# A change to a kernel

A Trainium2 kernel in raw Bass. Each change is traced through the code before it is run; then its result is given, and at the end why.

## The inputs

From the reference program:

~~~python
D_MODEL = 1024
BATCH = 1
SEQ = 512
DEPTH = 1
DEC_BATCH = 8
DEC_SEQ = 16
PAST_LEN = 256
CHUNK = 64
D_MIX = D_MODEL
D_CONV = D_MIX // 2
CONV_W = 3
N_HEADS = 8
HEAD_DIM = (D_MIX - D_CONV) // N_HEADS
N_KV_HEADS = 2
GROUP = N_HEADS // N_KV_HEADS
ROT_DIM = HEAD_DIM // 4
ROPE_THETA = 500000.0
N_IDX_HEADS = 8
IDX_DIM = 64
IDX_ROT_DIM = IDX_DIM // 4
TOP_K = 256
Q_BLOCK = 128
D_FF = 2816
EPS = 1e-6
SPLITS = (D_CONV, D_CONV, D_CONV,
          N_HEADS * HEAD_DIM, N_KV_HEADS * HEAD_DIM, N_KV_HEADS * HEAD_DIM,
          N_IDX_HEADS * IDX_DIM, IDX_DIM, N_IDX_HEADS)
D_IN = sum(SPLITS)
SPLIT_POINTS = tuple(int(s) for s in np.cumsum(SPLITS)[:-1])
kernel_name = 'hybrid_conv_dsa_macaron_stream_step'
_drawn_inputs = setup_inputs
def setup_inputs(seed: int = 0) -> dict:
    key = jax.random.key(seed)
    ks = jax.random.split(key, 24)
    f32 = jnp.float32
    nrm = lambda k, shape, s: jax.random.normal(k, shape, f32) * s
    gain = lambda k, n: 1.0 + nrm(k, (DEPTH, n), 0.02)
    return {
        'x_prompt': nrm(ks[0], (BATCH, SEQ, D_MODEL), 1.0),
        'x_sample': nrm(ks[1], (DEC_BATCH, DEC_SEQ, D_MODEL), 1.0),
        'cache_k': nrm(ks[2], (DEPTH, DEC_BATCH, PAST_LEN, N_KV_HEADS, HEAD_DIM), 1.0),
        'cache_v': nrm(ks[3], (DEPTH, DEC_BATCH, PAST_LEN, N_KV_HEADS, HEAD_DIM), 1.0),
        'cache_idx_k': nrm(ks[4], (DEPTH, DEC_BATCH, PAST_LEN, IDX_DIM), 1.0),
        'state_conv': nrm(ks[5], (DEPTH, DEC_BATCH, CONV_W - 1, D_CONV), 0.5),
        'ffn1_norm': gain(ks[6], D_MODEL),
        'ffn1_w_gate': nrm(ks[7], (DEPTH, D_MODEL, D_FF), D_MODEL ** -0.5),
        'ffn1_w_up': nrm(ks[8], (DEPTH, D_MODEL, D_FF), D_MODEL ** -0.5),
        'ffn1_w_down': nrm(ks[9], (DEPTH, D_FF, D_MODEL), D_FF ** -0.5),
        'mix_norm': gain(ks[10], D_MODEL),
        'w_in': nrm(ks[11], (DEPTH, D_MODEL, D_IN), D_MODEL ** -0.5),
        'conv_w': nrm(ks[12], (DEPTH, CONV_W, D_CONV), CONV_W ** -0.5),
        'q_norm': gain(ks[13], HEAD_DIM),
        'k_norm': gain(ks[14], HEAD_DIM),
        'idx_k_norm': gain(ks[15], IDX_DIM),
        'w_out': nrm(ks[16], (DEPTH, D_MIX, D_MODEL), D_MIX ** -0.5),
        'ffn2_norm': gain(ks[17], D_MODEL),
        'ffn2_w_gate': nrm(ks[18], (DEPTH, D_MODEL, D_FF), D_MODEL ** -0.5),
        'ffn2_w_up': nrm(ks[19], (DEPTH, D_MODEL, D_FF), D_MODEL ** -0.5),
        'ffn2_w_down': nrm(ks[20], (DEPTH, D_FF, D_MODEL), D_FF ** -0.5),
    }
def setup_inputs(seed=0):
    import zlib
    import numpy as np
    out = dict(_drawn_inputs(seed))
    spreads = {}
    factors = {'ffn1_norm': 3.549,
     'q_norm': 25.371,
     'k_norm': 8.607,
     'idx_k_norm': 3.037,
     'ffn2_norm': 8.0}
    for name, (base, spread) in spreads.items():
        noise = np.random.default_rng([zlib.crc32(name.encode()), seed]).standard_normal(out[name].shape)
        drawn = base * np.exp(spread * noise) if base else spread * noise
        out[name] = __import__('jax').numpy.asarray(drawn.astype(out[name].dtype))
    for name, factor in factors.items():
        out[name] = (out[name] * factor).astype(out[name].dtype)
    return out
~~~

## The kernel

This version passes the check below. Parts that the changes do not touch are left out, as marked.

~~~python
from contextlib import ExitStack
import numpy as np
import concourse.bass as bass
from concourse import mybir
F32 = mybir.dt.float32
F32R = mybir.dt.float32r
BF16 = mybir.dt.bfloat16
ALU = mybir.AluOpType
ACT = mybir.ActivationFunctionType
AX = mybir.AxisListType
P = 128
D = 1024
# ... lines 13 to 15 left out
SEQ, NB, NT, PAST = 512, 8, 16, 256
TOK = SEQ + NB * NT
# ... lines 18 to 26 left out
SD = PAST + P
# ... lines 28 to 35 left out
SETS = 2 * PAIRS
TAIL = 16
REST_ORDER = ((0, 1, 2), (2, 0, 1))
REST, DSETS = 6, 8
DN = REST + DSETS
ALL_SETS = SETS + DSETS
# ... lines 42 to 51 left out
NPROJ, NOUT = 12, 8
def trunk(nc, xt, gu1, dn1, gu2, dn2, wtok, wconv, wout, small, gains, kcache, vcache, ikcache,
          conv_past, tables, bf_tables, x_keep, y_out, k_out, v_out, ik_out, conv_out):
    with ExitStack() as ctx:
        def sb(name, shape, dt=F32):
            return ctx.enter_context(nc.sbuf_tensor(name, shape, dt))
        def sem(name):
            return ctx.enter_context(nc.semaphore(name))
# ... lines 60 to 62 left out
        x = sb("x", [P, C, TOK])
        with ExitStack() as operands_scope:
            xh = operands_scope.enter_context(nc.sbuf_tensor("xh", [P, C, TOK], F32R))
            xl = operands_scope.enter_context(nc.sbuf_tensor("xl", [P, C, TOK], F32R))
            ht = operands_scope.enter_context(nc.sbuf_tensor("ht", [P, 6 * TOK], F32R))
        hid = sb("hid", [P, NF * TOK])
        raw = sb("raw", [P, 2, 2048])
        wh = sb("wh", [P, 2, 2048], F32R)
        wl = sb("wl", [P, 2, 2048], F32R)
        rbc = sb("rbc", [P, TOK])
        sq_pair = sb("sq_pair", [P, 2 * TOK])
# ... lines 74 to 79 stand in the diff
        qgain = sb("qgain", [P, 1])
        gn = sb("gn", [P, 3, HD])
        tab = sb("tab", [P, 128 + 40 + 40 + 16 + 240 + 8 + 128])
        bft = sb("bft", [P, 9, P], BF16)
        cpast = sb("cpast", [P, 4, NB, 2])
        cstate = sb("cstate", [P, 4, NB + 1, 2])
# ... lines 86 to 114 left out
        zkv = sb("zkv", [P, TT, 256])
        zki = sb("zki", [P, TT, P])
        zwi = sb("zwi", [P, TT, 8])
        qit_k = sb("qit_k", [P, 4 * TOK])
        q_all = sb("q_all", [P, NG * TOK])
        kt = sb("kt", [P, TOK])
        kit = sb("kit", [P, TOK])
        ikc_v = sb("ikc_v", [P, 2048])
        score = sb("score", [P, 256 + 384 + 512 + SD + PAD])
        mask = sb("mask", [P, 128 + 256 + 384 + 512 + SD], BF16)
        rp = sb("rp", [P, 2, 512])
        conv_b0 = sb("conv_b", [P, TOK])
        conv_v, conv_b = (conv_v0, sqacc), (conv_b0, sq)
        conv_u = sb("conv_u", [P, 2 + SEQ + NB * (NT + 2)])
        conv_o = sb("conv_o", [P, 4, TOK])
        stat = sb("stat", [P, 3 * 40])
        head_ss = sb("head_ss", [P, 55])
        head_rs = sb("head_rs", [P, 55])
        wcols = sb("wcols", [P, NB])
        wfold = sb("wfold", [P, P])
        top8 = sb("top8", [P, 8])
        qit = qit_k[:, 0:4 * SEQ].rearrange("p (j t) -> p j t", j=4)
        qit_s = qit_k[:, 4 * SEQ:].rearrange("p (b j t) -> p j b t", b=NB, j=4)
        qt = q_all[:, 0:4 * SEQ].rearrange("p (j t) -> p j t", j=4)
        qt_s = q_all[:, 4 * SEQ:].rearrange("p (b j t) -> p j b t", b=NB, j=4)
        kct = qit_k[:, 0:2048].rearrange("p (b s) -> p b s", b=NB)
# ... lines 141 to 146 left out
        width = {0: 128, 1: 256, 2: 384, 3: 512, 4: SD}
# ... lines 148 to 201 left out
        proj_job = sem("proj_job")
# ... lines 203 to 229 left out
        exp_ready = sem("exp_ready")
        inverse_ready = sem("inverse_ready")
        p_ready = sem("p_ready")
        p_sample_ready = sem("p_sample_ready")
# ... lines 234 to 241 left out
        WITHOUT_PART = (12, 20, 28, 36)
        DOT_TILES = (3, 2)
        ATT_TILES = (3, 4, 2, 1, 0)
        ITEMS = [(t, n) for t in ATT_TILES for n in range(8)]
# ... lines 246 to 250 left out
        for b in range(NB):
# ... lines 252 to 257 left out
        for n, item in enumerate(ITEMS):
            place(("logit", n), 4 + n % 2)
            place(("turn", n), 6)
# ... lines 261 to 269 stand in the diff
        def item_of(job):
            return next(n for n in range(len(ITEMS)) if jobs_by(n) > job)
        PROJ_SPLITS = {0: U_CONV + 5, item_of(9): U_OUT}
# ... lines 273 to 283 stand in the diff
            a, b = X_PARTS[i]
            eng.dma_start(x[:, a:b, :], xt[:, a:b, :]).then_inc(x_in[i], 16)
# ... lines 286 to 305 left out
        def wait_bank_read(eng, job):
            b, k = bank_use[job]
            eng.wait_ge(bank_free[b], k + 1)
        def bank(job):
            return bank_use[job][0]
        def wait_unit_used(eng, U):
# ... lines 312 to 315 left out
            elif U < U_OUT:
                eng.wait_ge(proj_job, 2 * (U - U_CONV) + 2)
            else:
                eng.wait_ge(proj_job, NPROJ + 4 * (U - U_OUT) + 4)
        def turned_bank(t):
            if t == 4:
                return ps[:, 7, :].rearrange("p (b g t) -> p b g t", b=NB, g=NG)
            return ps[:, 7, :].rearrange("p (g t) -> p g t", g=NG)
        def weights(n):
            return (rp[:, 0, :], rp[:, 1, :], zq[:, 2, :], score[:, score_at[3]:score_at[3] + 512])[n % 4]
        def turned(n):
            m = ITEMS[n][1]
            return wt_pair[m % 2][:, m // 2 % 2, :]
        def nth_of_kind(n):
            return sum((t == 4) == (ITEMS[n][0] == 4) for t, m in ITEMS[:n])
        def attended(buf, t):
            if t == 4:
                return buf[:, 4:8, SEQ:TOK].rearrange("p g (b t) -> p b g t", b=NB)
            return buf[:, 4:8, t * P:(t + 1) * P]
        def operand(i, part, phase=0):
# ... lines 336 to 340 left out
            block = (xh, xl)[phase - 1]
            if i == 4:
                return quart_r[:, :, :] if part else block[:, 0:4, HALF:TOK]
# ... lines 344 to 389 left out
        block = ctx.enter_context(nc.Block())
        @block.sync
        def _(sp):
# ... lines 393 to 396 left out
            def ffn(k, gu, dn, kept):
# ... lines 398 to 413 left out
                else:
                    for s in range(2):
                        load(base + s, s, gu[s], 2048)
                    for c in range(C):
                        sp.wait_ge(proj_evac, NPROJ + NOUT + c + 1)
# ... lines 419 to 467 left out
        def _(pe):
# ... lines 469 to 623 left out
            def ffn(k):
# ... lines 625 to 627 left out
                else:
                    pe.wait_ge(lo_ready, base + 1)
                    for part, (cs, m) in enumerate((cs, m) for cs in (range(0, 4), range(4, 8)) for m in range(2)):
                        if cs[0] == 0:
                            pe.wait_ge(proj_evac, NPROJ + 2 * NOUT - 1 + m)
# ... lines 633 to 638 left out
                            mm = glu_part(0, m, c)
                            if part == 2 and c == 5:
                                column_sums(stage)
# ... lines 642 to 648 stand in the diff
                    glu_part(1, 0, c)
                pe.wait_ge(lo_ready, base + 2)
# ... lines 651 to 701 left out
            def dots_pair(t, j):
                for h in (2 * j, 2 * j + 1):
                    wait_bank_free(pe, ("dot", t, h))
                for h in (2 * j, 2 * j + 1):
                    job, r = ("dot", t, h), HD * (h % 2)
                    pe.matmul(ps[:, bank(job), 0:width[t]], qit[r:r + HD, j, t * P:(t + 1) * P],
                              kit[r:r + HD, 0:width[t]], start=True, stop=True)\
                        .then_inc(bank_full[bank(job)], 1)
            def dots_sample(b):
                job = ("dot", 4, b)
                wait_bank_free(pe, job)
                for r in (0, HD):
                    q = qit_k[r:r + HD, 4 * SEQ + b * HD:4 * SEQ + (b + 1) * HD]
                    pe.matmul(ps[r:r + HD, bank(job), 0:PAST], q, ikct[r:r + HD, b, :], start=True, stop=True)
                    mm = pe.matmul(ps[r:r + HD, bank(job), PAST:SD], q, kit[r:r + HD, SEQ:TOK],
                                   start=True, stop=True)
                mm.then_inc(bank_full[bank(job)], 1)
# ... lines 719 to 728 left out
            def proj_part(b, c):
# ... lines 730 to 745 left out
                if last:
                    mm.then_inc(proj_job, 1)
# ... lines 748 to 763 left out
            def logits_pair(n):
                t, m = ITEMS[n]
                for k in (n, n + 1):
                    wait_bank_free(pe, ("logit", k))
                for k in (n, n + 1):
                    r = HD * (k % 2)
                    pe.matmul(ps[:, bank(("logit", k)), 0:width[t]], qt[r:r + HD, m // 2, t * P:(t + 1) * P],
                              kt[r:r + HD, 0:width[t]], start=True, stop=True)\
                        .then_inc(bank_full[bank(("logit", k))], 1)
            def logits(n):
                if n >= len(ITEMS):
                    return
                if ITEMS[n][0] == 4:
                    logits_sample(n)
                elif n % 2 == 0:
                    logits_pair(n)
            def turn_weights(n):
                pe.wait_ge(p_sample_ready if ITEMS[n][0] == 4 else p_ready, nth_of_kind(n) + 1)
# ... lines 782 to 795 left out
            def weigh_four_heads(n):
                t, m = ITEMS[n]
# ... lines 798 to 800 left out
                blocks, cols = width[t] // P, 256 * (m // 4)
# ... lines 802 to 837 left out
            pe.matmul(ps[:, 6, 0:NB], wfold[:, :], same_b, start=True, stop=True).then_inc(bank_full[6], 1)
# ... lines 839 to 850 left out
                    tok_part(2, 1, 1 + n // 2, i)
            proj(0)
# ... lines 853 to 861 stand in the diff
                dots_pair(1, j)
                proj_part(2, 2 * j)
# ... lines 864 to 882 left out
            logits(0)
            proj(7)
            def filler(i):
# ... lines 886 to 888 left out
                    proj_part(8 + i // 8, i % 8)
                else:
# ... lines 891 to 898 stand in the diff
                    weigh_sample_values(n)
                elif n % 4 == 3:
                    weigh_four_heads(n)
            for i in range(parts_by(len(ITEMS) - 1), 64):
                filler(i)
            wait_bank_read(pe, ("pv", ATT_TILES[-1]))
            for b in range(NPROJ + NOUT, NPROJ + 2 * NOUT):
                proj(b)
            ffn(1)
        @block.scalar
        def _(act):
# ... lines 910 to 934 left out
            def ffn(k):
# ... lines 936 to 941 left out
                for c in range(C):
                    if k == 0:
                        act.wait_ge(x_in[x_part(c)], 16)
                    else:
                        act.wait_ge(proj_evac, NPROJ + NOUT + c + 1)
                        if c >= 4:
                            act.wait_ge(proj_job, NPROJ + 2 * NOUT)
# ... lines 949 to 1050 left out
                def down_period(q):
                    g, ahead = ALL_SETS * k + SETS + q, q + 1 < DSETS
# ... lines 1053 to 1161 left out
            def turned_out(job, dst, n, scale=1.0):
# ... lines 1163 to 1166 left out
                elif len(dst.shape) == 4:
                    src = src.rearrange("p (j b t) -> p j b t", j=n, b=NB)
                copy(dst, src, scale=scale).then_inc(bank_free[bank(job)], 1)
            def relu_out(t, h, n):
# ... lines 1171 to 1174 left out
                nc.scalar.activation(rp[:, n % 2, 0:width[t]], ps[:, bank(job), 0:width[t]], ACT.Relu)\
                    .then_inc(bank_free[bank(job)], 1)
            def exp_out(n):
                t, m = ITEMS[n]
                job = ("logit", n)
                out = weights(n)[:, 0:width[t]]
                low, total = stat[:, n:n + 1], stat[:, 40 + n:41 + n]
                if t == 4:
                    act.wait_ge(max_ready, nth_of_kind(n) + 1)
                    if n >= 4:
                        wait_bank_full(act, ("turn", n - 4))
                    nc.scalar.activation(out, ps[:, bank(job), 0:width[t]], ACT.Exp, bias=low, scale=-1.0,
                                         accum_out=total).then_inc(bank_free[bank(job)], 1)
                else:
                    wait_bank_read(act, job)
# ... lines 1190 to 1196 stand in the diff
                t, m = ITEMS[n]
                job = ("turn", n)
# ... lines 1199 to 1203 left out
                copy(turned(n)[:, 0:width[t]], ps[:, 6, 0:width[t]]).then_inc(bank_free[6], 1)
            def conv_hi(i):
                act.wait_ge(conv_done, i + 1)
                copy(xh[:, i, :], conv_o[:, i, :]).then_inc(cvh_ready, 1)
# ... lines 1208 to 1264 left out
            exp_out(0)
            normalise(0)
            exp_out(1)
# ... lines 1268 to 1293 stand in the diff
            act.wait_ge(kv_stored, 64)
            ffn(1)
        @block.vector
        def _(dve):
            chained = [0]
            def link(ins):
                chained[0] += 1
                ins.then_inc(dchain, 1)
                dve.wait_ge(dchain, chained[0])
# ... lines 1303 to 1308 left out
            def quarter_lo_of(U, q):
                dve.wait_ge(*((quarter_hi, quarters_before(U) + q + 1) if q < 3 else (hi_ready, U + 1)))
                ins = dve.tensor_tensor(quarter(wl, U, q), quarter(raw, U, q),
                                        quarter(wh, U, q).bitcast(F32), ALU.subtract)
                ins.then_inc(quarter_lo if q < 3 else lo_ready, 1)
            def operand_lo(stage, c):
                dve.wait_ge(xh_ready, C * stage + c + 1)
                dve.scalar_tensor_tensor(out=xl[:, c, :], in0=x[:, c, :], scalar=gain(stage, c),
                                         in1=xh[:, c, :].bitcast(F32), op0=ALU.mult, op1=ALU.subtract)\
# ... lines 1318 to 1324 left out
            def mean_squares(stage):
                dve.wait_ge(colsum_done, stage + 1)
                dve.tensor_scalar(var[:, :], ps[:, 7, 0:TT], 1.0 / D, EPS, ALU.mult, ALU.add)\
                    .then_inc(var_ready, 1)
            def diagonals(stage):
# ... lines 1330 to 1332 left out
                dve.tensor_tensor(sq[:, :].rearrange("p (t m) -> p t m", t=TT),
                                  ident.unsqueeze(1).broadcast_to([P, TT, P]),
                                  rstd[:, :].unsqueeze(2).broadcast_to([P, TT, P]), ALU.mult)\
# ... lines 1336 to 1340 left out
            def add_residual(c, b, scale):
                dve.scalar_tensor_tensor(out=halves(x[:, c, :]), in0=both(b), scalar=scale,
                                         in1=halves(x[:, c, :]), op0=ALU.mult, op1=ALU.add)\
                    .then_inc(rest_added, 1)
            def ffn(k):
# ... lines 1346 to 1376 left out
                def plain_out(u, s):
# ... lines 1378 to 1381 left out
                    dve.tensor_tensor(halves(hid[:, (TAIL + u) * TOK:(TAIL + u + 1) * TOK]), both(4 * s),
                                      halves(rbc[:, :]), ALU.mult).then_inc(glu_g_ready, 1)
                    dve.tensor_tensor(halves(glu_u[:, :]), both(4 * s + 2), halves(rbc[:, :]), ALU.mult)\
                        .then_inc(glu_free, 1)
                def plain_hid(u):
                    e, h = PLAIN * k + u, hid[:, (TAIL + u) * TOK:(TAIL + u + 1) * TOK]
                    dve.wait_ge(tanh_ready, e + 1)
                    dve.scalar_tensor_tensor(out=h, in0=glu_t[:, :], scalar=1.0, in1=h,
                                             op0=ALU.add, op1=ALU.mult).then_inc(glu_m_ready, 1)
                    dve.wait_ge(glu_free, e + 1)
                    dve.wait_ge(glu_m_ready, e + 1)
                    dve.tensor_tensor(h, h, glu_u[:, :], ALU.mult).then_inc(hid_ready, 1)
                def normalised(c):
                    dve.scalar_tensor_tensor(out=x[:, c, :], in0=x[:, c, :], scalar=gain(2 * k, c), in1=rbc[:, :],
                                             op0=ALU.mult, op1=ALU.mult).then_inc(xn_ready, 1)
# ... lines 1397 to 1427 left out
                def hid_at(block, i):
                    return hid[:, bass.ds(block * TOK + (0, TOK + HALF, HALF, TOK)[i], HALF)]
                def out_of(p, slot, i, block):
                    g = ALL_SETS * k + 2 * p + slot
                    dve.wait_ge(prod_done, 6 * g + (2, 5, 6)[i])
                    dve.wait_ge(snap_ready, 3 * g + (1, 3, 2)[i])
                    if slot:
                        dve.wait_ge(gated, 4 * (PAIRS * k + p) + i + 1)
                    dve.tensor_tensor(quart[:, i, :] if slot else hid_at(block, i),
                                      ps[:, 4 * slot + (1, 0, 2)[i], 0:HALF], snap[:, (0, 2, 1)[i], :], ALU.add)\
                        .then_inc(out_ready, 1)
                def gate_or_mul(p, slot, i, block):
                    g, h = ALL_SETS * k + 2 * p + slot, hid_at(block, i)
# ... lines 1441 to 1445 left out
                    if slot == 0:
                        dve.wait_ge(quart_tanh, 4 * (PAIRS * k + p) + i + 1)
                        dve.scalar_tensor_tensor(out=h, in0=quart[:, i, :], scalar=1.0,
                                                 in1=fourth if i == 3 else h, op0=ALU.add, op1=ALU.mult)\
                            .then_inc(gated, 1)
                    else:
                        dve.wait_ge(gated, 4 * (PAIRS * k + p) + i + 1)
                        dve.tensor_tensor(h, fourth if i == 3 else quart[:, i, :], h, ALU.mult)\
                            .then_inc(pair_hid, 1)
                def period(p, slot, block, ahead=True, early=False, second=False):
                    np_, ns = (p, 1) if slot == 0 else (p + 1, 0)
                    if ahead and not early:
                        set_sums(np_, ns)
                    out_of(p, slot, 0, block)
                    if early:
                        out_of(p, slot, 1, block)
                    if ahead:
# ... lines 1463 to 1465 left out
                    if ahead:
                        set_last_sum(np_, ns)
# ... lines 1468 to 1478 stand in the diff
                        out_of(p, slot, 1, block)
                    if not early:
                        out_of(p, slot, 2, block)
                    gate_or_mul(p, slot, 1, block)
                    if ahead:
# ... lines 1484 to 1491 stand in the diff
                        split_lo(base + GU + 2, 1, 1024)
                def rest_lo(n):
# ... lines 1494 to 1500 left out
                def down_set_lo(q, part):
                    g, slot = ALL_SETS * k + SETS + q, q % 2
                    if part == 3:
                        dve.wait_ge(hi_ready, base + GU + REST + q + 1)
                    else:
                        dve.wait_ge(set_hi, 3 * g + part + 1)
                    dve.tensor_tensor(ring(wl_flat, part), set_source(slot, part),
                                      ring(wh_flat, part).bitcast(F32), ALU.subtract)\
                        .then_inc(lo_ready if part == 3 else set_lo, 1)
# ... lines 1510 to 1519 left out
                def down_last_sum(q):
                    g, a = ALL_SETS * k + SETS + q, raw[:, q % 2, Q4:2 * Q4]
                    dve.wait_ge(set_lo, 3 * g + 1)
                    dve.wait_ge(sum_ready, 4 * g + 3)
                    dve.tensor_tensor(a, a, sums[:, 0:Q4], ALU.subtract).then_inc(sum_ready, 1)
# ... lines 1525 to 1532 left out
                def add_snap(q, i):
                    dve.wait_ge(snap_ready, 3 * (ALL_SETS * k + SETS + q) + (1, 3, 2)[i])
                    wait_x_added(q)
                    dve.scalar_tensor_tensor(out=x_part_of(q, i), in0=snap[:, (0, 2, 1)[i], :], scalar=0.25,
                                             in1=x_part_of(q, i), op0=ALU.mult, op1=ALU.add)\
                        .then_inc(snap_added, 1)
                def add_bank(q, i):
# ... lines 1540 to 1546 left out
                    dve.scalar_tensor_tensor(out=x_part_of(q, i), in0=ps[:, 4 * (q % 2) + (1, 0, 2, 0)[i], 0:HALF],
                                             scalar=0.25, in1=x_part_of(q, i), op0=ALU.mult, op1=ALU.add)\
                        .then_inc(set_added if i == 3 else out_ready, 1)
                def down_period(q):
                    ahead = q + 1 < DSETS
                    if q == 4:
                        hid_operand_lo(2, 5)
                    elif ahead:
                        down_sums(q + 1)
                    add_snap(q, 0)
                    add_bank(q, 0)
                    if q == 4:
# ... lines 1559 to 1565 stand in the diff
                        dve.wait_ge(xt_ready, 12 * k + 10)
                        dve.wait_ge(xo_lo, operand_no(k, 2, 0))
                        token_sum(H_SOURCE[2][2], hid_quadrant(2, 1, 1), H_SOURCE[2][3])
                    if q == 3:
                        hid_operand_lo(2, 1)
# ... lines 1571 to 1576 stand in the diff
                        down_last_sum(q + 1)
                    if q == 0:
                        hid_operand_lo(2, 4)
                    if q == 3:
                        hid_operand_lo(2, 2)
                    if ahead:
                        down_set_lo(q + 1, 1)
# ... lines 1584 to 1597 left out
                    if ahead:
                        down_set_lo(q + 1, 2)
                    add_bank(q, 3)
                    if ahead:
                        down_set_lo(q + 1, 3)
# ... lines 1603 to 1611 left out
                plain_hid(0)
# ... lines 1613 to 1617 left out
                plain_hid(1)
# ... lines 1619 to 1637 left out
                plain_hid(2)
# ... lines 1639 to 1642 left out
                operand_rest(6)
                period(0, 0, pair_block(0), early=True)
                period(0, 1, pair_block(0), second=True)
# ... lines 1646 to 1651 stand in the diff
                    dve.wait_ge(x_back[half], 64 * (k + 1))
                    if j < 3:
                        dve.wait_ge(down_done, 3 * (2 * k + half) + j + 1)
# ... lines 1655 to 1683 left out
                down_set_lo(0, 0)
                down_last_sum(0)
                down_set_lo(0, 1)
                add_rest(1, 0)
                add_rest(1, 1)
                down_set_lo(0, 2)
                add_rest(1, 2)
                add_rest(1, 3)
                down_set_lo(0, 3)
                for q in range(DSETS):
                    down_period(q)
            def rotate(z, n, ready):
# ... lines 1696 to 1699 left out
                dve.tensor_tensor(a, x1, cos, ALU.mult)
                dve.tensor_tensor(b, x2, sin, ALU.mult)
                dve.tensor_tensor(c, x1, sin, ALU.mult)
                link(dve.tensor_tensor(d, x2, cos, ALU.mult))
                dve.tensor_tensor(x1, a, b, ALU.subtract)
                ins = dve.tensor_tensor(x2, c, d, ALU.add)
                if ready is None:
                    link(ins)
                else:
                    ins.then_inc(ready, 1)
            def squares_of(z, n, at, t0, tn):
                s = sq[:, 0:tn * n * HD].rearrange("p (t n d) -> p t n d", t=tn, n=n)
                link(dve.tensor_tensor(s, z[:, t0:t0 + tn], z[:, t0:t0 + tn], ALU.mult))
# ... lines 1713 to 1719 left out
            def mean_of_squares(n, at, ss_ready):
                ss = head_ss[:, at:at + TT * n]
                dve.tensor_scalar(ss, ss, 1.0 / HD, EPS, ALU.mult, ALU.add).then_inc(ss_ready, 1)
# ... lines 1723 to 1730 left out
            def add_head(t, h):
# ... lines 1732 to 1737 left out
                else:
                    dve.wait_ge(relu_used, n)
                    ins = dve.scalar_tensor_tensor(out=s, in0=r, scalar=w, in1=s, op0=ALU.mult, op1=ALU.add)
# ... lines 1741 to 1753 left out
            def proj_out(b):
                dve.wait_ge(proj_job, b + 1)
# ... lines 1756 to 1777 left out
            def conv_lo(i):
                dve.wait_ge(cvh_ready, i + 1)
                dve.tensor_tensor(xl[:, i, :], conv_o[:, i, :], xh[:, i, :].bitcast(F32), ALU.subtract)\
                    .then_inc(cvl_ready, 1)
            def masked_min(n):
                t, m = ITEMS[n]
                job = ("logit", n)
                low, negated = stat[:, n:n + 1], ps[:, bank(job), 0:width[t]]
                wait_bank_full(dve, job)
                if t == 4:
                    dve.tensor_reduce(low, negated, AX.X, ALU.min).then_inc(max_ready, 1)
                    return
                if t:
                    dve.wait_ge(mask_ready, ATT_TILES.index(t) + 1)
                if n >= 4:
                    wait_bank_full(dve, ("turn", n - 4))
                dve.tensor_tensor_reduce(weights(n)[:, 0:width[t]], negated, masks[t], 1.0, BIG,
                                         ALU.add, ALU.min, low).then_inc(bank_free[bank(job)], 1)
            def inverse_total(n):
                dve.wait_ge(exp_ready, nth_of_kind(n) + 1)
                dve.reciprocal(stat[:, 80 + n:81 + n], stat[:, 40 + n:41 + n]).then_inc(inverse_ready, 1)
            def normalise(n):
                t, m = ITEMS[n]
                job = ("logit", n)
                wait_bank_read(dve, job)
                link(dve.reciprocal(stat[:, 80 + n:81 + n], stat[:, 40 + n:41 + n]))
                dve.tensor_scalar(weights(n)[:, 0:width[t]], weights(n)[:, 0:width[t]], stat[:, 80 + n:81 + n],
                                  None, ALU.mult).then_inc(p_sample_ready, 1)
# ... lines 1806 to 1840 left out
            dve.tensor_copy(wcols[:, :], ps[:, 6, 0:NB]).then_inc(bank_free[6], 1)
# ... lines 1842 to 1854 left out
            def weigh_sample(b):
# ... lines 1856 to 1862 left out
                dve.tensor_scalar(rp[:, b % 2, 0:SD], ps[:, bank(job), 0:SD], 0.0, wcols[:, b:b + 1],
                                  ALU.max, ALU.mult).then_inc(bank_free[bank(job)], 1)
            for b in range(NB):
# ... lines 1866 to 1902 left out
            proj_out(6)
            masked_min(0)
# ... lines 1905 to 1922 stand in the diff
                    mixer_lo(PROJ_SPLITS[n])
                if n in QUARTERS:
# ... lines 1925 to 1933 stand in the diff
                proj_out(b)
                if b == NPROJ + NOUT:
                    mixer_lo(U_OUT + 3)
                if b == NPROJ + NOUT + 3:
                    mixer_lo(U_FFN2)
                if b >= NPROJ + NOUT + 4:
                    operand_lo(2, b - (NPROJ + NOUT + 4))
                    if b > NPROJ + NOUT + 4:
                        add_squares(2, b - (NPROJ + NOUT + 4))
            ffn(1)
        @block.gpsimd
        def _(pool):
            chained = [0]
            def link(ins):
                chained[0] += 1
                ins.then_inc(pchain, 1)
                pool.wait_ge(pchain, chained[0])
            def root(out, in_):
                return pool.tensor_tensor(out, in_, half_pow[:, 0:in_.shape[1]], ALU.pow)
            def norm_factors(stage):
                pool.wait_ge(var_ready, stage + 1)
# ... lines 1955 to 1960 stand in the diff
            norm_factors(1)
            pool.wait_ge(set_added, DSETS)
            pool.memset(scores[4][:, SD:SD + PAD], -NEVER).then_inc(score_fill, 1)
            link(pool.memset(conv_u[:, 0:2], 0.0))
            link(pool.memset(masks[0], 0.0))
# ... lines 1966 to 1969 left out
            u_samples = conv_u[:, 2 + SEQ:].rearrange("p (b t) -> p b t", b=NB)
            samples = lambda ap: ap.rearrange("p (b t) -> p b t", b=NB)
            def conv(i):
                v, b = conv_v[i % 2], conv_b[i % 2]
                link(pool.tensor_copy(u_samples[:, :, 0:2], cpast[:, i, :, :]))
                pool.wait_ge(proj_evac, 3 * i + 2)
                pool.tensor_tensor(conv_u[:, 2:2 + SEQ], v[:, 0:SEQ], rbc[:, 0:SEQ], ALU.mult)
                link(pool.tensor_tensor(u_samples[:, :, 2:], samples(v[:, SEQ:TOK]),
                                        samples(rbc[:, SEQ:TOK]), ALU.mult))
                pool.tensor_copy(cstate[:, i, 0, :], conv_u[:, SEQ:SEQ + 2])
                pool.tensor_copy(cstate[:, i, 1:, :], u_samples[:, :, NT:])
                for j in range(3):
                    dst = conv_o[:, i, :] if j == 0 else v[:, :]
                    pool.tensor_scalar(dst[:, 0:SEQ], conv_u[:, j:j + SEQ], conv_w(i, j), 1.0, ALU.mult,
                                       ALU.mult)
                    link(pool.tensor_scalar(samples(dst[:, SEQ:TOK]), u_samples[:, :, j:j + NT],
                                            conv_w(i, j), 1.0, ALU.mult, ALU.mult))
                    if j:
                        link(pool.tensor_tensor(conv_o[:, i, :], conv_o[:, i, :], v[:, :], ALU.add))
                pool.wait_ge(proj_evac, 3 * i + 3)
                pool.tensor_tensor(conv_o[:, i, :], conv_o[:, i, :], b[:, :], ALU.mult)\
                    .then_inc(conv_done, 1)
# ... lines 1992 to 1997 stand in the diff
    inv = np.float32(500000.0) ** (-np.arange(ROT, dtype=np.float32) * np.float32(2.0 / (2 * ROT)))
    ang = pos[:, None] * inv[None, :].astype(np.float32)
    lay = lambda a: a.astype(np.float32).reshape(TT, P, ROT).transpose(1, 0, 2).reshape(P, TT * ROT)
    return lay(np.cos(ang)), lay(np.sin(ang))
def tables():
# ... lines 2003 to 2007 left out
    same_b = (p[:, None] // NT == np.arange(NB)[None, :]).astype(np.float32)
# ... lines 2009 to 2013 left out
def bf_tables():
    p = np.arange(P)
    expand = (p[:, None, None] // NT == np.arange(NB)[None, :, None]) & (
        p[:, None, None] % NT == p[None, None, :] % NT)
    return np.concatenate([expand, np.eye(P, dtype=bool)[:, None, :]], axis=1).astype(mybir.dt.np(BF16))
def lay_out(i):
    a = {k: np.asarray(v) for k, v in i.items()}
    x_all = np.concatenate([a["x_prompt"].reshape(SEQ, D), a["x_sample"].reshape(NB * NT, D)])
# ... lines 2022 to 2088 left out
~~~

## The check

Each version is built for the chip and then run in the instruction-level simulator with its race detector on. The run must end, and the outputs must be finite and agree with the reference within bounds. A version can fail by a data race, a semaphore race, a deadlock, NaN or inf, wrong values, a read of memory that it has not written, or a refusal by the build. The simulator fills memory that was never written with NaN and refuses most reads of bytes that still belong to an earlier tile.

## Change 1, to the kernel above

~~~diff
--- before.py
+++ after.py
@@ -74,6 +74,7 @@
         sqacc, sq = sq_pair[:, 0:TOK], sq_pair[:, TOK:2 * TOK]
         ones = sb("ones", [P, P])
         half_pow = sb("half_pow", [P, 40])
+        minus_one = sb("minus_one", [P, 1])
         var = sb("var", [P, TT])
         rstd = sb("rstd", [P, TT])
         sm = sb("sm", [P, 39])
@@ -261,9 +262,9 @@
             if item[1] == 7:
                 place(("pv", item[0]), 7)
         def parts_by(n):
-            if n < 10:
-                return min(4 * (n + 1), 32)
-            return 32 + n - 9 - sum(m <= n for m in WITHOUT_PART)
+            if n < 8:
+                return 4 * (n + 1)
+            return 32 + n - 8 - sum(m <= n for m in WITHOUT_PART)
         def jobs_by(n):
             parts = parts_by(n)
             return 8 + parts // 8 if parts <= 32 else 12 + (parts - 32) // 4
@@ -273,11 +274,14 @@
         QUARTERS = {14 + q: (U_OUT + 1, q) for q in range(4)}
         QUARTERS |= {item_of(15) + 1 + n: (U_OUT + 2, q) for q, n in enumerate((0, 1, 2, 6))}
         CONV_QUARTERS = (0, 1, 3, 5)
+        GPSIMD_FROM = 12
+        def issued_by(n):
+            return min(n + 3 if n < 15 else 19 if n == 15 else n + 5, len(ITEMS))
         TOK_OUTS = (2, 4, 6, 7)
         ROUNDS = {4: {0: 1, 1: 2, 2: 2, 3: 1, 4: 2, 5: 1},
                   2: {5: 1, 6: 2, 7: 1, 10: 1, 11: 1, 12: 1, 13: 1},
-                  1: {n: 1 for n in (0, 1, 2, 3, 4, 5, 6, 7, 14, 15, 16, 17, 18, 19, 20, 21)}}
-        CONV_SPLITS = {8: (0, 1), 9: (2, 3)}
+                  1: {n: 1 for n in (0, 1, 3, 5, 6, 7, 8, 9, 12, 13, 14, 15, 16, 17, 18, 19)}}
+        CONV_SPLITS = {8: (0,), 9: (1,), 10: (2,), 11: (3,)}
         def x_part(c):
             return next(i for i, (a, b) in enumerate(X_PARTS) if a <= c < b)
         def load_x(eng, i):
@@ -642,7 +646,7 @@
                     mm.then_inc(unit_done, 1)
                 pe.wait_ge(*((lo_ready, base + 2) if k else (part_lo, 5)))
                 for c in range(C):
-                    if k == 0 and c == 4:
+                    if k == 0 and c == 3:
                         column_sums(stage)
                     if k == 0 and c == 6:
                         broadcast_rstd(stage)
@@ -853,9 +857,11 @@
             pe.wait_ge(ikc_in, 32)
             dots_sample(0)
             dots_sample(1)
+            dots_sample(2)
             for b in range(NB):
-                if b + 2 < NB:
-                    dots_sample(b + 2)
+                if b in (2, 4, 6):
+                    for ahead in range(b + 1, min(b + 3, NB)):
+                        dots_sample(ahead)
                 proj_part(1, b)
                 sum_heads(b)
             for j in range(4):
@@ -891,8 +897,8 @@
                     proj_part(12 + (i - 32) // 4, i % 4)
             for n in range(len(ITEMS)):
                 turn_weights(n)
-                if n + 2 < len(ITEMS):
-                    logits(n + 2)
+                for ahead in range(issued_by(n - 1), issued_by(n)):
+                    logits(ahead)
                 for i in range(parts_by(n - 1), parts_by(n)):
                     filler(i)
                 if ITEMS[n][0] == 4:
@@ -1190,7 +1196,7 @@
                     nc.scalar.activation(out, out, ACT.Exp, bias=low, scale=-1.0, accum_out=total)\
                         .then_inc(exp_ready, 1)
             def normalise(n):
-                act.wait_ge(inverse_ready, nth_of_kind(n) + 1)
+                act.wait_ge(inverse_ready, n + 1)
                 out = weights(n)[:, 0:width[ITEMS[n][0]]]
                 copy(out, out, scale=stat[:, 80 + n:81 + n]).then_inc(p_ready, 1)
             def weights_out(n):
@@ -1268,26 +1274,23 @@
             for n in range(len(ITEMS)):
                 if n == 8 * (n // 8) in (8, 16):
                     attended_hi(n // 8 - 1)
+                if n in CONV_SPLITS:
+                    act.wait_ge(proj_job, NPROJ)
+                    for i in CONV_SPLITS[n]:
+                        conv_hi(i)
                 weights_out(n)
-                if n + 1 < len(ITEMS) and ITEMS[n + 1][0] != 4:
+                if n + 1 < 8:
                     normalise(n + 1)
                 if n in PROJ_SPLITS:
                     mixer_hi(PROJ_SPLITS[n])
-                if n in CONV_SPLITS:
-                    act.wait_ge(proj_job, NPROJ)
-                    for i in CONV_SPLITS[n][:1]:
-                        conv_hi(i)
                 if n in (25, 33):
                     attended_hi(n // 8 - 1)
                 if n in QUARTERS and ITEMS[n][0] != 4:
                     quarter_hi_of(*QUARTERS[n])
-                if n + 2 < len(ITEMS):
-                    exp_out(n + 2)
+                for ahead in range(issued_by(n - 1), issued_by(n)):
+                    exp_out(ahead)
                 if n in QUARTERS and ITEMS[n][0] == 4:
                     quarter_hi_of(*QUARTERS[n])
-                if n in CONV_SPLITS:
-                    for i in CONV_SPLITS[n][1:]:
-                        conv_hi(i)
             attended_hi(len(ATT_TILES) - 1)
             mixer_hi(U_OUT + 3)
             mixer_hi(U_FFN2)
@@ -1468,11 +1471,11 @@
                     else:
                         rest_lo(0)
                         split_lo(base + GU + 1, 0, 1024)
+                    if second:
+                        out_of(p, slot, 1, block)
                     gate_or_mul(p, slot, 0, block)
                     if early:
                         out_of(p, slot, 2, block)
-                    if second:
-                        out_of(p, slot, 1, block)
                     if ahead:
                         set_rest(np_, ns, 1)
                     if not early and not second:
@@ -1484,8 +1487,6 @@
                         set_rest(np_, ns, 2)
                     gate_or_mul(p, slot, 2, block)
                     gate_or_mul(p, slot, 3, block)
-                    if second:
-                        plain_hid(3)
                     if ahead:
                         set_rest(np_, ns, 3)
                     else:
@@ -1559,7 +1560,7 @@
                         hid_operand_lo(2, 6)
                     if q == 0:
                         hid_operand_lo(2, 0)
-                    if ahead and q != 4:
+                    if ahead and q not in (4, 5):
                         down_set_lo(q + 1, 0)
                         down_last_sum(q + 1)
                     if q == 1:
@@ -1571,6 +1572,9 @@
                     add_snap(q, 2)
                     add_snap(q, 1)
                     add_bank(q, 1)
+                    if q == 5:
+                        down_set_lo(q + 1, 0)
+                        down_last_sum(q + 1)
                     if q == 4:
                         down_set_lo(q + 1, 0)
                         down_sums(q + 1)
@@ -1646,6 +1650,7 @@
                 with dve.Fori(1, PAIRS - 1) as i:
                     for s in range(2):
                         period(i, s, 2 * (i - 1))
+                plain_hid(3)
                 period(PAIRS - 1, 0, pair_block(PAIRS - 1))
                 period(PAIRS - 1, 1, pair_block(PAIRS - 1), ahead=False)
                 def add_rest(half, j):
@@ -1905,18 +1910,23 @@
             masked_min(1)
             inverse_total(0)
             top_rounds(2, 5)
+            inverse_total(1)
             proj_out(7)
             for n in range(len(ITEMS)):
                 if n == 16 or n == 8:
                     attended_lo(n // 8 - 1)
-                if n + 1 < len(ITEMS):
-                    (normalise if ITEMS[n + 1][0] == 4 else inverse_total)(n + 1)
-                if n + 2 < len(ITEMS):
-                    masked_min(n + 2)
+                for i in CONV_SPLITS.get(n, ()):
+                    conv_lo(i)
+                if 8 <= n + 1 < GPSIMD_FROM:
+                    normalise(n + 1)
+                for ahead in range(issued_by(n - 1), issued_by(n)):
+                    masked_min(ahead)
                 for t, rounds in ROUNDS.items():
                     top_rounds(t, rounds.get(n, 0))
                     if n == max(rounds):
                         mask_of(t)
+                if n + 2 < 8:
+                    inverse_total(n + 2)
                 for b in range(jobs_by(n - 1), jobs_by(n)):
                     proj_out(b)
                 if n in PROJ_SPLITS:
@@ -1925,9 +1935,6 @@
                     quarter_lo_of(*QUARTERS[n])
                 if n in (25, 33):
                     attended_lo(n // 8 - 1)
-                if n in CONV_SPLITS:
-                    for i in CONV_SPLITS[n]:
-                        conv_lo(i)
             for b in range(jobs_by(len(ITEMS) - 1), NPROJ + 2 * NOUT):
                 if b == NPROJ + NOUT - 1:
                     attended_lo(len(ATT_TILES) - 1)
@@ -1955,6 +1962,7 @@
                 root(rstd[:, :], var[:, :]).then_inc(rstd_ready, 1)
             pool.memset(ones[:, :], 1.0).then_inc(ones_set, 1)
             pool.memset(half_pow[:, :], -0.5).then_inc(ones_set, 1)
+            pool.memset(minus_one[:, :], -1.0)
             pool.memset(cstate[:, :, :, :], 0.0).then_inc(ones_set, 1)
             pool.wait_ge(ones_set, 3)
             norm_factors(0)
@@ -1992,6 +2000,18 @@
             pool.wait_ge(q_ready, 1)
             for i in range(4):
                 conv(i)
+            def normalise(n):
+                t, m = ITEMS[n]
+                if t == 4:
+                    wait_bank_read(pool, ("logit", n))
+                else:
+                    pool.wait_ge(exp_ready, nth_of_kind(n) + 1)
+                total, inverse, p = stat[:, 40 + n:41 + n], stat[:, 80 + n:81 + n], weights(n)[:, 0:width[t]]
+                link(pool.tensor_tensor(inverse, total, minus_one[:, :], ALU.pow))
+                pool.tensor_scalar(p, p, inverse, 1.0, ALU.mult, ALU.mult)\
+                    .then_inc(p_sample_ready if t == 4 else p_ready, 1)
+            for n in range(GPSIMD_FROM, len(ITEMS)):
+                normalise(n)
             norm_factors(2)
 def rotation_tables():
     pos = np.concatenate([np.arange(SEQ), PAST + np.arange(NB * NT) % NT]).astype(np.float32)
~~~

### Trace

1. Hunks in order.
 - `minus_one`: new [P, 1] fp32 tensor in SBUF.
 - `parts_by`: part 32 moves from item 10 to item 9, and the later parts follow.
 - `issued_by`, `GPSIMD_FROM`, `ROUNDS[1]`, `CONV_SPLITS`: new schedule constants.
 - TensorE: `column_sums` at c == 3; `dots_sample` lookahead; `logits` by `issued_by`.
 - ScalarE: `inverse_ready` count; `normalise` only for items 0 to 7; `conv_hi` moved; `exp_out` by `issued_by`.
 - VectorE: `out_of(p, 1, 1)` moved ahead of a gate; `plain_hid(3)` moved past the `Fori`; `down_set_lo(6, 0)` and `down_last_sum(6)` later at q == 5; `inverse_total`, `conv_lo`, `normalise` and `masked_min` rescheduled.
 - GpSimd: a memset of `minus_one`, and `normalise` for items 12 to 39.

2. `minus_one` costs one column, so space barely grows. Its memset has no semaphore. Is it complete before `ALU.pow` reads it? The memset of `cstate` follows it on the same queue with `.then_inc(ones_set, 1)`, and `pool.wait_ge(ones_set, 3)` comes next. The Trainium skill's PSUM page calls the GpSimd queue strict FIFO, but its GPSIMD page warns that the eight cores are not held together between instructions. Here each core reads only its own partitions of `minus_one`, and the third increment needs all cores to finish the later memset. The first read is far behind that wait.

3. Operands of the GpSimd `normalise`. `weights(n)` lies in `rp`, `zq` or `score`, and `stat` is an SBUF tensor, so no PSUM operand reaches GpSimd. `pow` already runs there in `root`, and `tensor_scalar` with a column scalar runs in `conv`. The value total^-1 is the former reciprocal. `link` orders the inverse before its use.

4. Item order is tile 3 (0–7), tile 4 (8–15), tile 2 (16–23), tile 1 (24–31), tile 0 (32–39). `issued_by(-1)` = 2 and `issued_by(0)` = 3, so trip 0 issues item 2. Trip 14 issues 16; trip 15 issues 17 and 18; trip 16 issues 19 and 20; trip 17 issues 21; trip 35 issues 39; later trips issue nothing. Items 0 and 1 stay outside the loops. Every item is issued once.

5. `p_sample_ready` now has two producers: VectorE for 8–11 and GpSimd for 12–15. Can GpSimd's increment for 12 stand in for VectorE's for 11, so that `turn_weights(11)`, which waits for 4, passes early? GpSimd's item 12 waits for the bank read by `exp_out(12)`, which waits `max_ready` 5. That comes from `masked_min(12)` in VectorE trip 10, behind `normalise(11)` in the same trip. VectorE is FIFO and its increments come at completion, so increment 4 precedes increment 5.

6. `p_ready` likewise: ScalarE gives 1–8 and GpSimd gives 9 onward. GpSimd's item 16 waits `exp_ready` 9, from `exp_out(16)` in ScalarE trip 14. `normalise(7)` is in ScalarE trip 6. Ordered. `nth_of_kind(16) + 1` = 9 matches.

7. Weight buffers form a ring of four while lookahead grows to four. Does `masked_min(20)` overwrite item 16's weights too early? It runs in VectorE trip 16 after `wait_bank_full(dve, ("turn", n - 4))`, here turn 16. TensorE issues `turn_weights(16)` at the head of trip 16, after GpSimd's increment 9. Sample items have the same wait inside `exp_out`. The reader has finished before the writer starts.

8. Logit banks 4 and 5. TensorE trip 14 issues pair 16, 17 after `exp_out(14)` and `exp_out(15)` (ScalarE trips 12, 13). Trip 15 issues pair 18, 19, needing `masked_min(16)` and `(17)` in VectorE trips 14 and 15; `(17)` waits only turn 13. Trip 16 issues 20, 21, needing `masked_min(18)` in trip 15 and `(19)` in trip 16; 19 waits turn 15. `masked_min(20)` then follows. Trip 18 issues 22, 23, needing `(20)` and `(21)`, which wait turns 16 and 17. Each wait points to an earlier position, so no cycle forms.

9. Early items. `inverse_total(0)`, then `(1)` before the loop, then `(n + 2)` in trip n: 8 increments, consumed as `n + 1` by ScalarE. In trip 0 `inverse_total(2)` waits `exp_out(2)`, which ScalarE reaches after `weights_out(0)` and `normalise(1)`, using inverse 2, already given. `masked_min(2)` precedes in VectorE trip 0. In trip 1, item 3 needs turn 1, which needs `normalise(1)` from ScalarE trip 0. In trip 4, item 6 needs `weights_out(4)`, whose buffer may need `weigh_four_heads(3)`; TensorE trip 3 gets there with job 8 evacuated in VectorE trip 1. It advances.

10. Masks. `ROUNDS[1]` still has 16 entries and ends at 19. `masked_min(24)` comes in trip 20, after `mask_of(1)` in trip 19. Tile 2's mask is made in trip 13 and `masked_min(16)` is in trip 14. Neither wait precedes its producer in the queue.

11. Convolution operands. `parts_by` gives parts 32, 33, 34, 35 at trips 9, 10, 11, 13; `CONV_SPLITS` prepares chunks 0–3 at 8–11. `conv_hi(0)` needs `proj_job` 12, reached by part 31 in TensorE trip 7. `conv_lo(0)` in VectorE trip 8 needs `conv_hi(0)`, which stands ahead of `weights_out(8)`. The wait for part 32 is left out. If it asked for all four chunks, TensorE trip 9 would block turn 10, hence `weights_out(10)` and `conv_hi(3)`; the per-chunk counters `cvh_ready` and `cvl_ready` allow a wait for one chunk.

12. Is GpSimd late for item 12? Its `conv(3)` needs `proj_evac` 12 from `proj_out(11)` in VectorE trip 7, well before turn 12. `norm_factors(2)` now follows item 39, and the second feed-forward starts after that anyway.

13. `item_of(9)` stays 3. `item_of(15)` goes from 27 to 26 (32 + 18 − 2 = 48 parts), so U_OUT + 2 quarters are at 27, 28, 29, 33, after job 15 ends in TensorE trip 26. At trip 33 ScalarE runs `attended_hi(3)` before its quarter and VectorE the reverse; `attended_hi(3)` needs only TensorE trip 31, so there is no circle.

14. `dots_sample`: before, 2 was issued at b = 0 and 4 at b = 2; both stay so. Only 3, 5 and 7 move one trip later, still before their `sum_heads`. Lookahead never grows.

15. Feed-forward moves. `out_of(0, 1, 1)` passes only `gate_or_mul` of part 0, and its own waits on `prod_done`, `snap_ready` and `gated` travel with it. `plain_hid(3)` keeps its waits and writes its own `hid` block; whether `glu_t` or `glu_u` shares bytes with loop buffers is left out. At q == 5 `down_set_lo(6, 0)` and `down_last_sum(6)` move behind `add_bank(5, 1)`, a place q == 4 already uses; ScalarE's order there is left out. `column_sums` one chunk earlier has its waits left out.

16. Weighing: no printed line breaks. The riskiest new access is GpSimd sharing `p_sample_ready`, closed by `.then_inc(max_ready, 1)` behind `normalise(11)`. What remains is a possible hang through unseen waits at part 32, `plain_hid(3)` or q == 5. The forecast is a pass.

Verdict before the run: it passes the check (chance of passing: 77 in 100).

### Result

The version passed the check. It also gave the right result on a Trainium2 chip.

## Why change 1 passed

A near version was refused by the build:

~~~text
AssertionError: tensor_scalar on nc.gpsimd: op0=divide and op1=bypass must each be one of bypass, add, subtract, mult, max, min, is_equal, is_gt, is_ge, is_le, is_lt, the Pool engine's TENSOR_SCALAR op set (neuron-cc: NCC_IXCG966 "Instruction engine check failed (Pool)"; a bit-vector op pair is a Vector-engine-only form there, NCC_IBIR766). not_equal and the bit-vector ops run on nc.vector.tensor_scalar; divide, pow, mod and abs_max on neither engine's tensor_scalar
  line 2080, in build: trunk(nc, **args)
  line 1946, in trunk: @block.gpsimd
  line 2002, in _: divide(n)
  line 2000, in divide: pool.tensor_scalar(p, p, stat[:, 40 + n:41 + n], None, ALU.divide).then_inc(p_ready, 1)
~~~

From that version to this one (the hunks that bear on the fault; 6 others are left out):

~~~diff
--- before.py
+++ after.py
@@ -75,4 +75,5 @@
         ones = sb("ones", [P, P])
         half_pow = sb("half_pow", [P, 40])
+        minus_one = sb("minus_one", [P, 1])
         var = sb("var", [P, TT])
         rstd = sb("rstd", [P, TT])
@@ -274,9 +275,12 @@
         QUARTERS |= {item_of(15) + 1 + n: (U_OUT + 2, q) for q, n in enumerate((0, 1, 2, 6))}
         CONV_QUARTERS = (0, 1, 3, 5)
+        GPSIMD_FROM = 12
+        def issued_by(n):
+            return min(n + 3 if n < 15 else 19 if n == 15 else n + 5, len(ITEMS))
         TOK_OUTS = (2, 4, 6, 7)
         ROUNDS = {4: {0: 1, 1: 2, 2: 2, 3: 1, 4: 2, 5: 1},
                   2: {5: 1, 6: 2, 7: 1, 10: 1, 11: 1, 12: 1, 13: 1},
-                  1: {n: 1 for n in (0, 1, 2, 3, 4, 5, 6, 7, 14, 15, 16, 17, 18, 19, 20, 21)}}
-        CONV_SPLITS = {8: (0, 1), 9: (2, 3)}
+                  1: {n: 1 for n in (0, 1, 3, 5, 6, 7, 8, 9, 12, 13, 14, 15, 16, 17, 18, 19)}}
+        CONV_SPLITS = {8: (0,), 9: (1,), 10: (2,), 11: (3,)}
         def x_part(c):
             return next(i for i, (a, b) in enumerate(X_PARTS) if a <= c < b)
@@ -1908,16 +1911,21 @@
             inverse_total(0)
             top_rounds(2, 5)
+            inverse_total(1)
             proj_out(7)
             for n in range(len(ITEMS)):
                 if n == 16 or n == 8:
                     attended_lo(n // 8 - 1)
-                if n + 1 < 16:
-                    (normalise if ITEMS[n + 1][0] == 4 else inverse_total)(n + 1)
-                if n + 2 < len(ITEMS):
-                    masked_min(n + 2)
+                for i in CONV_SPLITS.get(n, ()):
+                    conv_lo(i)
+                if 8 <= n + 1 < GPSIMD_FROM:
+                    normalise(n + 1)
+                for ahead in range(issued_by(n - 1), issued_by(n)):
+                    masked_min(ahead)
                 for t, rounds in ROUNDS.items():
                     top_rounds(t, rounds.get(n, 0))
                     if n == max(rounds):
                         mask_of(t)
+                if n + 2 < 8:
+                    inverse_total(n + 2)
                 for b in range(jobs_by(n - 1), jobs_by(n)):
                     proj_out(b)
@@ -1958,4 +1963,5 @@
             pool.memset(ones[:, :], 1.0).then_inc(ones_set, 1)
             pool.memset(half_pow[:, :], -0.5).then_inc(ones_set, 1)
+            pool.memset(minus_one[:, :], -1.0)
             pool.memset(cstate[:, :, :, :], 0.0).then_inc(ones_set, 1)
             pool.wait_ge(ones_set, 3)
@@ -1995,10 +2001,16 @@
             for i in range(4):
                 conv(i)
-            def divide(n):
-                pool.wait_ge(exp_ready, nth_of_kind(n) + 1)
-                p = weights(n)[:, 0:width[ITEMS[n][0]]]
-                pool.tensor_scalar(p, p, stat[:, 40 + n:41 + n], None, ALU.divide).then_inc(p_ready, 1)
-            for n in range(16, len(ITEMS)):
-                divide(n)
+            def normalise(n):
+                t, m = ITEMS[n]
+                if t == 4:
+                    wait_bank_read(pool, ("logit", n))
+                else:
+                    pool.wait_ge(exp_ready, nth_of_kind(n) + 1)
+                total, inverse, p = stat[:, 40 + n:41 + n], stat[:, 80 + n:81 + n], weights(n)[:, 0:width[t]]
+                link(pool.tensor_tensor(inverse, total, minus_one[:, :], ALU.pow))
+                pool.tensor_scalar(p, p, inverse, 1.0, ALU.mult, ALU.mult)\
+                    .then_inc(p_sample_ready if t == 4 else p_ready, 1)
+            for n in range(GPSIMD_FROM, len(ITEMS)):
+                normalise(n)
             norm_factors(2)
 def rotation_tables():
~~~

The place most easily broken is the softmax normalisation moved to GpSimd for items 12 to 39, because that engine's `tensor_scalar` accepts few operations. The near version divided on that engine, for items 16 to 39, in one instruction, `pool.tensor_scalar(p, p, stat[:, 40 + n:41 + n], None, ALU.divide)`, and the build refused it. The message gives the rule: each op must be in Pool's TENSOR_SCALAR set, which has `mult` but not `divide` or `pow`.

This version splits the division. `link(pool.tensor_tensor(inverse, total, minus_one[:, :], ALU.pow))` forms the reciprocal by `tensor_tensor`, the form in which the passing `root` already uses `ALU.pow`. Then `pool.tensor_scalar(p, p, inverse, 1.0, ALU.mult, ALU.mult)` scales by a column, as `conv` already does. `link` makes the inverse complete before it is read.

`minus_one` is filled before the `cstate` memset, and `pool.wait_ge(ones_set, 3)` follows. All these operands start at partition 0 and span the same partitions, so each core reads the part of `minus_one` that it wrote itself.

The second risk is two engines raising `p_sample_ready`. `normalise(11)` comes before `masked_min(12)` on VectorE, and GpSimd's item 12 depends on the latter through `max_ready`, so counts 4 and 5 stay ordered. No run shows the kernel without that order (not run).

The trace in hindsight. The forecast was right. Step 3 decided it: it matched `ALU.pow` to `root` and the column-scaled multiply to `conv`, the two forms that avoid the refused `divide`. It did not state Pool's op set, which only the message prints. The count arithmetic recounts: 8 increments of `inverse_ready`, 16 rounds for tile 1, part 32 at trip 9, and `item_of(15)` at 26. Step 11 left the wait for part 32 open, step 13 spoke for the unprinted body of `attended_hi`, and step 15 left open bytes of `glu_t` and `glu_u`, ScalarE's order at q == 5 and the waits in `column_sums`. The pass settles these as harmless in the simulator. The separate run on the chip gave the right result.

To carry over. When normalisation moves to GpSimd, check each op against the set that engine allows for that instruction form: here `divide` in `tensor_scalar` is refused, while `pow` in `tensor_tensor` followed by `mult` in `tensor_scalar` builds. Then check that the hand-over between two producers of one semaphore is ordered.
